# A change to a kernel

A Trainium2 kernel in raw Bass. Each change is traced through the code before it is run; then its result is given, and at the end why.

## The inputs

From the reference program:

~~~python
D_MODEL = 2048
BATCH = 1
SEQ = 256
DEPTH = 1
DEC_BATCH = 8
DEC_SEQ = 1
PAST_LEN = 2048
PAGE_SIZE = 128
S5_WIDTH = D_MODEL // 2
S5_GROUP = 16
S5_GROUPS = S5_WIDTH // S5_GROUP
S5_STATE = 64
HG_WIDTH = D_MODEL // 2
HG_HEAD_DIM = 128
HG_HEADS = HG_WIDTH // HG_HEAD_DIM
HG_CHUNK = 64
SPLIT_SIZES = (S5_WIDTH, HG_WIDTH, HG_WIDTH, HG_WIDTH, HG_WIDTH, D_MODEL, D_MODEL)
IN_COLS = sum(SPLIT_SIZES)
SPLIT_POINTS = tuple(np.cumsum(SPLIT_SIZES)[:-1].tolist())
N_GROUPS = 4
EXPERTS_PER_GROUP = 8
N_EXPERTS = N_GROUPS * EXPERTS_PER_GROUP
TOP_K = 2
D_EXPERT = 256
PLE_DIM = 256
DEEPNORM_ALPHA = (2 * DEPTH) ** 0.25
DEEPNORM_BETA = (8 * DEPTH) ** -0.25
LN_EPS = 1e-5
RMS_EPS = 1e-6
DT_MIN = 1e-3
DT_MAX = 1e-1
kernel_name = "s5_hgrn2_gated_parallel_hiermoe_decoder_step"
F32 = jnp.float32
~~~

The reference program's inputs, by name, type and shape:

~~~text
x_prompt: float32 [1, 256, 2048]
x_sample: float32 [8, 1, 2048]
p_prompt: float32 [1, 1, 256, 256]
p_sample: float32 [1, 8, 1, 256]
state_s5_re: float32 [1, 8, 64, 64]
state_s5_im: float32 [1, 8, 64, 64]
state_hgrn: float32 [1, 8, 8, 128, 128]
w_in: float32 [1, 2048, 9216]
s5_lambda_re: float32 [1, 64, 64]
s5_lambda_im: float32 [1, 64, 64]
s5_log_dt: float32 [1, 64]
s5_b_re: float32 [1, 64, 64, 16]
s5_b_im: float32 [1, 64, 64, 16]
s5_c_re: float32 [1, 64, 16, 64]
s5_c_im: float32 [1, 64, 16, 64]
s5_d: float32 [1, 1024]
s5_w_glu: float32 [1, 1024, 1024]
hg_lower_bounds: float32 [1, 1024]
hg_norm_gain: float32 [1, 128]
w_branch_a: float32 [1, 1024, 2048]
w_branch_b: float32 [1, 1024, 2048]
w_out: float32 [1, 2048, 2048]
ln1_gain: float32 [1, 2048]
ln1_bias: float32 [1, 2048]
w_group_router: float32 [1, 2048, 4]
b_group_router: float32 [1, 4]
w_expert_router: float32 [1, 2048, 32]
b_expert_router: float32 [1, 32]
w_exp_gate: float32 [1, 32, 2048, 256]
w_exp_up: float32 [1, 32, 2048, 256]
w_exp_down: float32 [1, 32, 256, 2048]
w_ple_proj: float32 [1, 256, 2048]
w_ple_gate: float32 [1, 2048, 2048]
ln2_gain: float32 [1, 2048]
ln2_bias: float32 [1, 2048]
~~~

## The kernel

This version passes the check below. Parts that the changes do not touch are left out, as marked.

~~~python
from contextlib import ExitStack
import numpy as np
import concourse.bass as bass
from concourse import mybir
F32 = mybir.dt.float32
F32R = mybir.dt.float32r
I32 = mybir.dt.int32
U32 = mybir.dt.uint32
ALU = mybir.AluOpType
ACT = mybir.ActivationFunctionType
AX_X = mybir.AxisListType.X
P = 128
# ... lines 13 to 31 left out
PLANS = [[[0, 1, 2, 3], [4, 5, 6, 7]] + QUADS[:2] + PAIRS[4:6] + QUADS[2:]] + [PAIRS] * 4
# ... lines 33 to 39 left out
TOK = [(0, 128), (128, 128), (256, 8)]
NORM_ORDER = (2, 0, 1)
LEVELS = [1, 2, 4, 8, 16, 32, 64]
C_ID, C_LT, C_IO, C_MJ, C_MC, C_MB, C_CS = 0, 128, 256, 384, 388, 390, 392
C_RS = 408
C_MASK = C_RS + 512
C_END = C_MASK + 8 * 128
def shape_constants():
    r = np.arange(128)
    c = np.zeros((128, C_END), np.float32)
    c[:, C_ID:C_ID + 128] = np.eye(128)
    c[:, C_LT:C_LT + 128] = r[:, None] < r[None, :]
    c[:, C_IO:C_IO + 128] = r[None, :]
    c[:, C_MJ:C_MJ + 4] = (r[:, None] // 32) == np.arange(4)
    c[:, C_MC:C_MC + 2] = ((r[:, None] // 16) % 2) == np.arange(2)
    c[:, C_MB:C_MB + 2] = (r[:, None] // 64) == np.arange(2)
    for h in range(HG):
        c[:, C_CS + h * HG + h] = 1.0 / 128
        c[h, C_RS + h * 128:C_RS + (h + 1) * 128] = 1.0
    c[:, C_MASK:C_MASK + 128] = np.eye(128)
    for n, w in enumerate(LEVELS):
        s, t = r[:, None], r[None, :]
        c[:, C_MASK + (n + 1) * 128:C_MASK + (n + 2) * 128] = (
            (s // (2 * w) == t // (2 * w)) & (s // w % 2 == 0) & (t // w % 2 == 1))
    return c
RD = 4
RH = 2
BLK_IN, BLK_GLU, BLK_BB, BLK_BA, BLK_O, BLK_END = 0, 18, 20, 24, 28, 32
N_IN, N_GLU, N_BB, N_BA, N_O, N_END = 0, 72, 76, 84, 92, 108
SPLIT_IN = 8
def is_split(n):
    return n < 4 * SPLIT_IN or n >= N_GLU
def split_count(n):
    return n if n <= 4 * SPLIT_IN else (4 * SPLIT_IN if n <= N_GLU else n - N_GLU + 4 * SPLIT_IN)
def build(nc, t, outs):
    base = (nc.sbuf_base + 63) // 64 * 64
    end = nc.sbuf_usable_end
    R_CONST = base
    R_XT = R_CONST + 17920
    R_Z = R_XT + KD * NT * 4
    ZSZ = KW * NT * 4
    R_GAB = R_Z + 5 * ZSZ
    R_RAW = R_GAB + 2 * KD * NT * 4
    R_HI = R_RAW + RD * 8192
    R_AR = R_HI + RH * 8192
    assert R_AR + 59520 <= end
    used_const = [R_CONST]
    def at(name, off, shape, dt=F32):
        return nc.alloc_sbuf_tensor_at(name, shape, dt, offset=off)
    def const(name, shape, dt=F32):
        size = 4
        for s in shape[1:]:
            size *= s
        off = used_const[0]
        used_const[0] = off + (size + 31) // 32 * 32
        assert used_const[0] <= R_XT, name
        return at(name, off, shape, dt)
    ident = const("ident", [P, 128])
    lowtri = const("lowtri", [P, 128])
    iota = const("iota", [P, 128])
    ones = const("ones", [P, 128])
    small = const("small", [P, 24])
    maskJ, maskC, maskB = small[:, 0:4], small[:, 4:6], small[:, 6:8]
    colsel = small[:, 8:24].rearrange("p (h m) -> p h m", h=HG)
    rowsel_at = used_const[0]
    rowsel = const("rowsel", [HG, HG, 128])
    masks_at = used_const[0]
    masks = const("masks", [P, 8, 128])
    dskip = const("dskip", [P, KW])
    gnorm = const("gnorm", [P, 1])
    lbraw = const("lbraw", [P, KW])
    lb = const("lb", [P, KW])
    oml = const("oml", [P, KW])
    sigtmp_at = used_const[0]
# ... lines 114 to 119 stand in the diff
    stats = const("stats", [P, 3, 4, 6])
    mv = const("mv", [P, 3, 2])
    rstd = const("rstd", [P, 3])
    nmr = const("nmr", [P, 3])
    XT = at("XT", R_XT, [P, KD, NT])
    U = at("U", R_Z, [P, KW, NT])
    Q = at("Q", R_Z + ZSZ, [P, KW, NT])
    FG = at("FG", R_Z + 2 * ZSZ, [P, KW, NT])
    IV = at("IV", R_Z + 3 * ZSZ, [P, KW, NT])
    G = at("G", R_Z + 4 * ZSZ, [P, KW, NT])
    GA = at("GA", R_GAB, [P, KD, NT])
    GB = at("GB", R_GAB + KD * NT * 4, [P, KD, NT])
    XH = at("XH", R_GAB, [P, KD, NT], F32R)
    XL = at("XL", R_GAB + KD * NT * 4, [P, KD, NT], F32R)
    raw = at("raw", R_RAW, [P, RD, 2048])
    lo = at("lo", R_RAW, [P, RD, 2048], F32R)
    hi = at("hi", R_HI, [P, RH, 2048], F32R)
    xtok = at("xtok", R_AR, [P, 3, D])
    Pr = at("Pr", R_AR, [P, NST, HALF])
    Pi = at("Pi", R_AR + 16384, [P, NST, HALF])
    BBT = at("BBT", R_AR + 32768, [P, 2, KW, 128])
    CT = at("CT", R_AR + 40960, [P, 2, KW, 128])
    wA = at("wA", R_AR + 49152, [P, 2, T])
    wB = at("wB", R_AR + 51200, [P, 2, T])
    ws = at("ws", R_AR + 53248, [P, 2, T])
    xst = at("xst", R_AR + 55296, [P, 2, 2, T])
    o = R_Z + 3 * ZSZ
    braw = at("braw", o, [P, 2, NST, 16])
    craw = at("craw", o + 4096, [P, 2, KW, 64])
    o = R_Z + 4 * ZSZ
    yblk = at("yblk", o, [P, 2, NST, 32])
    o = R_Z + ZSZ
    ptmp = at("ptmp", o, [P, NST, 64])
    o = R_Z + 2 * ZSZ
    bbz = at("bbz", o, [P, 2, NST, 16])
    btmp = at("btmp", o + 4096, [P, NST, 16])
    par = at("par", o + 6144, [P, 16, NST])
    o = R_AR + 49152
    parnat = at("parnat", o, [NST, 3, 128])
    snat = at("snat", o + 1536, [P, 2, 2, 128])
    dtn = at("dtn", o + 3584, [NST, 2])
    sT = at("sT", o + 3616, [P, 2, 256])
    ublk = at("ublk", o + 5664, [P, KW, 4, NB])
    st1 = at("st1", o + 6688, [P, 256])
    st2 = at("st2", o + 7712, [P, 256])
    assert o + 8736 <= R_AR + 59392
    PP = at("PP", R_AR, [P, HG, T])
    SS = at("SS", R_AR + 4096, [P, HG, T])
    kt = at("kt", R_AR + 8192, [P, 2, HG, T])
    qt = at("qt", R_AR + 16384, [P, 2, HG, T])
    Sc = at("Sc", R_AR + 24576, [P, HG, 2, 128])
    kk = at("kk", R_AR + 28672, [P, HG, NT])
    ktok = at("ktok", R_AR + 32896, [P, 2, HG, 128])
    vtok = at("vtok", R_AR + 36992, [P, 2, HG, 128])
    S0 = at("S0", R_AR + 41088, [P, HG, 128])
    stS = at("stS", R_AR + 43136, [P, 2, NB, 128])
    sktok = at("sktok", R_AR + 51328, [NB, HG * 128])
    svtok = at("svtok", R_AR + 53376, [NB, HG * 128])
    svblk = at("svblk", R_AR + 55424, [NB, NB, 128])
    Sf = at("Sf", R_AR + 4096, [P, HG, 128])
    O4 = at("O4", R_AR + 8192, [P, HG, NT])
    sq = at("sq", R_AR + 12448, [P, HG, NT])
    rr = at("rr", R_AR + 24576, [HG, 2, NT])
    YGH = at("YGH", R_AR, [P, KW, NT], F32R)
    YGL = at("YGL", R_AR + ZSZ, [P, KW, NT], F32R)
    YAH = at("YAH", R_AR + 2 * ZSZ, [P, KW, NT], F32R)
    YAL = at("YAL", R_AR + 3 * ZSZ, [P, KW, NT], F32R)
    YBH = at("YBH", R_AR + 4 * ZSZ, [P, KW, NT], F32R)
    YBL = at("YBL", R_AR + 5 * ZSZ, [P, KW, NT], F32R)
    MH = at("MH", R_Z + ZSZ, [P, KD, NT], F32R)
    ML = at("ML", R_Z + 3 * ZSZ, [P, KD, NT], F32R)
    htok = at("htok", R_AR, [P, 3, D])
    wrr = at("wrr", R_AR + 40960, [P, KD, 36])
    rbias = at("rbias", R_AR + 47104, [P, 36])
    pT = at("pT", R_AR + 50272, [P, 2, NT])
    ptok = at("ptok", R_AR + 52416, [P, 3, 256])
    HT = at("HT", R_XT, [P, KD, NT])
    plebuf = at("plebuf", sigtmp_at, [P, 4, NT])
    atok = at("atok", R_Z, [P, 3, D])
    hH = at("hH", R_AR + 24576, [P, 2, KD, 128], F32R)
    hL = at("hL", R_AR, [P, 2, KD, 128], F32R)
    hS = at("hS", R_AR + 52384, [P, KD, 128], F32R)
    assert R_AR + 52384 + 8192 <= end
    selm = at("selm", R_AR + 40960, [P, 2, 2, 256], F32R)
    sels = at("sels", R_AR + 45056, [P, 2, 256], F32R)
    SelT = at("SelT", R_AR + 47104, [P, 2, NT], F32R)
    outh = at("outh", R_AR + 16384, [P, 2, 512], F32R)
    outl = at("outl", R_AR + 20480, [P, 2, 512], F32R)
    Xg = at("Xg", R_Z + 24576, [P, KD, 256])
    mslot = [at(f"mslot{n}", off, [P, 2048]) for n, off in enumerate(
        [R_GAB + 8192 * q for q in range(4)] + [R_RAW + 8192 * q for q in range(4)] + [R_HI, R_HI + 8192])]
    gsil = at("gsil", masks_at, [P, FE])
    hid = at("hid", masks_at + 1024, [P, FE])
# ... lines 213 to 219 stand in the diff
    lnrow = at("lnrow", R_AR + 45568, [KD, 2, 128])
    wsum = at("wsum", R_AR + 46720, [P, 2, 36])
    wall = at("wall", R_AR + 47264, [P, 2, 36])
    diag = at("diag", sigtmp_at, [P, 2, NT])
    spread_ln = at("spread_ln", R_AR + 16384, [P, 2, NT])
    small_at = [rowsel_at]
    def router_small(name, shape, dt=F32):
        size = 4
        for x in shape[1:]:
            size *= x
        off = small_at[0]
        small_at[0] = off + (size + 31) // 32 * 32
        assert small_at[0] <= rowsel_at + 2048, name
        return at(name, off, shape, dt)
    logit = router_small("logit", [P, 3, 36])
    lg8 = router_small("lg8", [P, 3, 8])
    gmx = router_small("gmx", [P, 3, 8])
    gix = router_small("gix", [P, 3, 8], U32)
    gif = router_small("gif", [P, 3, 8])
    ing = router_small("ing", [P, 3, 8])
    emx = router_small("emx", [P, 3, 8])
    eix = router_small("eix", [P, 3, 8], U32)
    eif = router_small("eif", [P, 3, 8])
    gex = router_small("gex", [P, 3, 4])
    rsm = router_small("rsm", [P, 3, 8])
    ctmp = router_small("ctmp", [P, 3, 8])
    mem8 = router_small("mem8", [P, 2, 3, EPG])
    o = R_Z
    beats = at("beats", o, [P, NEXP - FIXED, NEXP - FIXED])
    key = at("key", o + 3200, [P, NEXP])
    place = at("place", o + 3328, [P, NEXP])
    whose = at("whose", o + 3456, [P, NEXP])
    total = at("total", o + 3584, [P, NEXP])
    choice = at("choice", o + 3712, [P, 2, 3, NEXP])
    spot = at("spot", o + 4480, [P, 2, 3, NEXP])
    spotid = at("spotid", o + 5248, [P, 2, 3])
    memn = at("memn", o + 5312, [P, 3, NEXP])
    over = at("over", o + 5696, [P, 6])
    inall = at("inall", o + 5728, [P, 3, NEXP])
    ln1 = const("ln1", [P, 2, KD])
    lnk = const("lnk", [P, 2, KD])
    warm = const("warm", [P, 1])
    oh = const("oh", [P, 3, GROUPS])
    mem = const("mem", [P, 3, NEXP])
    comb = const("comb", [P, 3, NEXP])
    rank = const("rank", [P, 3, NEXP])
    flagf = const("flagf", [P, 2])
    flag = const("flag", [P, 1], I32)
    order = const("order", [P, NEXP], I32)
    with ExitStack() as ctx:
        def sem(name):
            return ctx.enter_context(nc.semaphore(name))
        bank = [ctx.enter_context(nc.psum_tensor(f"bank{n}", [P, 512], F32)) for n in range(8)]
        s_const, s_id, s_vec = sem("const_loaded"), sem("identity_loaded"), sem("vectors_loaded")
        s_x = [sem("x_left_loaded"), sem("x_right_loaded")]
        s_par, s_bc = sem("s5_params_loaded"), sem("s5_bc_loaded")
        ln_ld, p_ld, r_ld, ln2_ld = sem("ln1_loaded"), sem("p_loaded"), sem("router_loaded"), sem("ln2_loaded")
        landed = [sem(f"chunk_landed{s}") for s in range(RD)]
        m_land = [sem(f"expert_chunk_landed{n}") for n in range(RM)]
        hi_done, lo_done, chunk_used = sem("high_done"), sem("low_done"), sem("chunk_used")
        acc_ready = sem("tile_summed")
        acc_read = [sem(f"bank{m}_read") for m in range(4)]
        sig_ready = sem("sigmoid_ready")
        misc_ready = sem("side_bank_ready")
        misc_read = {b: sem(f"side_bank{b}_read") for b in (4, 5, 6, 7)}
        chain = sem("vector_chain")
        xh_done, xt_done = sem("x_high_done"), sem("x_split_done")
        a_hi, a_lo, a_raw = sem("act_high"), sem("act_low"), sem("act_raw")
        s_ones = sem("ones_set")
        lb_diff, lb_exp = sem("lower_bound_diff"), sem("lower_bound_exp")
        dt_exp, dt_wide = sem("dt_exp"), sem("dt_wide")
        ang_ready, trig_done, abs_done = sem("angle_ready"), sem("trig_done"), sem("abs_done")
# ... lines 292 to 296 left out
        outT, st_out = sem("states_transposed"), sem("stores_done")
# ... lines 298 to 315 left out
        ple_sum, ple_sig = sem("ple_gate_summed"), sem("ple_sigmoid_done")
# ... lines 317 to 349 left out
        misc = {}
# ... lines 351 to 375 left out
        for rnd, plan in enumerate(PLANS):
            for g, experts in enumerate(plan):
# ... lines 378 to 385 left out
            down_places(rnd, len(plan) - 1)
# ... lines 387 to 399 left out
        def side_read(eng, name):
            n, b, use = misc[name]
# ... lines 402 to 413 left out
        def _(pe):
            ring = [4, 5, 6, 7]
            def side(name):
# ... lines 417 to 419 left out
                misc[name] = (len(misc), b, uses[b])
# ... lines 421 to 425 left out
            def mm(out, w, x, start, stop):
                return nc.tensor.matmul(out, w, x, start=start, stop=stop)
# ... lines 428 to 432 left out
            for k in range(KD):
# ... lines 434 to 436 left out
                for tt, (t0, tn) in enumerate(TOK):
                    last = nc.tensor.transpose(b[:, t0:t0 + tn], xtok[0:tn, tt, k * 128:(k + 1) * 128],
                                               ident[0:tn, 0:tn])
# ... lines 440 to 481 left out
            def hgrn(hg, p):
                H0 = hg * HG
                if p == 0:
                    for c in range(2):
                        b = side(("v", hg, c))
                        for hh in range(HG):
                            last = nc.tensor.transpose(b[:, hh * 128:(hh + 1) * 128],
                                                       IV[:, H0 + hh, c * 128:(c + 1) * 128], ident[:, :])
                        last.then_inc(misc_ready, 1)
                    pe.wait_ge(h_k, hg + 1)
                    for name, src, h0 in (("sv", IV, H0), ("sk", kk, 0)):
                        b = side((name, hg))
                        for hh in range(HG):
                            last = nc.tensor.transpose(b[0:NB, hh * 128:(hh + 1) * 128],
                                                       src[:, h0 + hh, T:NT], ident[:, :])
# ... lines 497 to 513 left out
                if p == 8:
                    pe.wait_ge(h_kts, hg + 1)
                    for c in range(2):
                        b = side(("k", hg, c))
                        for hh in range(HG):
                            last = nc.tensor.transpose(b[:, hh * 128:(hh + 1) * 128],
                                                       kt[:, 0, hh, c * 128:(c + 1) * 128], ident[:, :])
# ... lines 521 to 565 left out
            for c in range(N_GLU):
                if c == 1:
                    pe.wait_ge(dt_wide, 1)
                    b = side("par")
                    for i in range(3):
                        last = nc.tensor.transpose(b[:, 32 * i:32 * i + 32], parnat[:, i, :],
                                                   ident[0:32, 0:32])
                    last.then_inc(misc_ready, 1)
                if c == 5 or c == 6:
                    pe.wait_ge(blk_ready, c - 4)
                    for ri in range(2):
                        for half in range(2):
                            b = side((c, ri, half))
                            for q in range(4):
                                k = half * 4 + q
                                last = nc.tensor.transpose(
                                    b[:, q * 128:(q + 1) * 128],
                                    yblk[:, ri].rearrange("p t c -> p (t c)")[:, k * 128:(k + 1) * 128],
                                    ident[:, :])
                            last.then_inc(misc_ready, 1)
                if c == 7:
                    b = side("s")
                    for q in range(4):
                        last = nc.tensor.transpose(b[:, q * 128:(q + 1) * 128], snat[:, q // 2, q % 2, :],
                                                   ident[:, :])
# ... lines 591 to 614 left out
                if c == S5_END:
# ... lines 616 to 619 left out
                    for ri in range(2):
                        last = nc.tensor.transpose(b[0:NST, ri * 128:(ri + 1) * 128], fin[:, ri, :],
                                                   ident[:, :])
                    last.then_inc(misc_ready, 1)
                    b = side("xso")
                    for q in range(4):
                        last = nc.tensor.transpose(b[:, q * 128:(q + 1) * 128],
                                                   xs[:, q // 2, (q % 2) * 128:(q % 2 + 1) * 128], ident[:, :])
# ... lines 628 to 658 left out
            for k in range(2):
                for tt, (t0, tn) in enumerate(TOK):
                    last = nc.tensor.transpose(b2[k][:, t0:t0 + tn], ptok[0:tn, tt, k * 128:(k + 1) * 128],
                                               ident[0:tn, 0:tn])
# ... lines 663 to 665 left out
            for i in range(2):
                last = nc.tensor.transpose(b[:, i * KD:(i + 1) * KD], lnrow[:, i, :], ident[0:KD, 0:KD])
# ... lines 668 to 678 left out
            def to_tokens(name, src, ready):
                def go(j):
                    pe.wait_ge(ready, j + 1)
                    for tt, (t0, tn) in enumerate(TOK):
                        b = side((name, j, tt))
                        for q in range(4):
                            last = nc.tensor.transpose(b[0:tn, q * 128:(q + 1) * 128],
                                                       src[:, 4 * j + q, t0:t0 + tn], ident[:, :])
# ... lines 687 to 690 left out
            def logits_by_token():
                b = side("log")
                pe.wait_ge(logT_read, 1)
                for tt, (t0, tn) in enumerate(TOK):
                    last = nc.tensor.transpose(b[0:tn, tt * 36:(tt + 1) * 36], logT[:, t0:t0 + tn],
                                               ident[0:36, 0:36])
# ... lines 697 to 757 left out
            def ple_tokens(cb):
                pe.wait_ge(ple_mul, 4 * cb + 4)
                for tt, (t0, tn) in enumerate(TOK):
                    b = side(("ple", cb, tt))
                    for q in range(4):
                        last = nc.tensor.transpose(b[0:tn, q * 128:(q + 1) * 128], plebuf[:, q, t0:t0 + tn],
                                                   ident[:, :])
# ... lines 765 to 771 left out
            def rest(j):
                for tt, (t0, tn) in enumerate(TOK):
                    b = side(("rest", j, tt))
                    for q in range(4):
                        last = nc.tensor.transpose(b[0:tn, q * 128:(q + 1) * 128], HT[:, 4 * j + q, t0:t0 + tn],
                                                   ident[:, :])
                    last.then_inc(misc_ready, 1)
            def slots(rnd, g):
# ... lines 780 to 785 left out
                for tt, (t0, tn) in enumerate(TOK):
                    last = nc.tensor.transpose(b[:, t0:t0 + tn], sel[tt], ident[0:tn, 0:tn])
# ... lines 788 to 867 left out
            def down(rnd, g, after=None):
                ne = len(PLANS[rnd][g])
                width = 128 // ne
                stored(("hid", rnd, g))
                for h, (n0, n1) in enumerate(pieces(rnd, g)):
                    if after is not None and h:
                        for nb in range(*pieces(rnd, g)[h - 1]):
                            after(nb)
                    slot = [m_at["d", rnd, g, h, i] for i in range(ne)]
                    for i in range(ne):
                        m_landed(pe, slot[i])
                    for nb in range(n0, n1):
                        banks_free(nb)
                        for j in range(2):
                            for i in range(ne):
                                rows = slice(width * i, width * (i + 1))
                                at_ = (j * (n1 - n0) + nb - n0) * 512
                                last = mm(bank[nb][rows, :], hidT[:, j, rows],
                                          mslot[slot[i] % RM][:, at_:at_ + 512], j == 0, j == 1)
                                if nb == n1 - 1 and j == 1:
                                    last.then_inc(m_used, 1)
                if after is not None:
                    for nb in range(*pieces(rnd, g)[-1]):
                        after(nb)
                downs[0] += 1
            def turn(rnd, g):
                b = side(("hid", rnd, g))
                pe.wait_ge(hid_done, first_group[rnd] + g + 1)
                for j in range(2):
                    last = nc.tensor.transpose(b[:, j * 128:(j + 1) * 128], hid[:, j * 128:(j + 1) * 128],
                                               ident[:, :])
                last.then_inc(misc_ready, 1)
            def expert_round(rnd):
                groups = len(PLANS[rnd])
                if rnd == 0:
                    ring[:] = [5, 6, 7]
                else:
                    for u in range(8):
                        gather(rnd, 0, u)
                for g in range(groups):
                    nxt = next_block(rnd, g)
                    def between(s):
                        if g >= 2 and s < 2:
                            scatter(rnd, g - 2, 2 * s)
                            scatter(rnd, g - 2, 2 * s + 1)
                        if (rnd, g) == (0, REST_AT):
                            rest(s)
                        if (rnd, g, s) == (0, 0, 1):
                            counts()
                        if nxt is not None:
                            gather(rnd, nxt, 2 * s)
                            gather(rnd, nxt, 2 * s + 1)
                        if s == 2:
                            slots(rnd, g)
                        if (rnd, g, s) == (0, 0, 2):
                            spread_scalars()
                        if (rnd, g, s) == (0, groups - 1, 3):
                            norm_rows(0)
                        if rnd == 0 and g in PLE_AT:
                            for kq in PLE_SLICE.get(s, ()):
                                ple_gate(PLE_AT[g], kq)
                            if s == 3:
                                ple_projection(PLE_AT[g])
                    gate_up(rnd, g, between)
                    if g:
                        down(rnd, g - 1)
                    if rnd == 0 and g in PLE_AT:
                        ple_tokens(PLE_AT[g])
                    turn(rnd, g)
                for nb in range(4):
                    scatter(rnd, groups - 2, nb)
                down(rnd, groups - 1, lambda nb: scatter(rnd, groups - 1, nb))
            def norm_rows(again):
# ... lines 941 to 948 stand in the diff
            with pe.If(more > 0):
                for rnd in range(1, len(PLANS)):
                    expert_round(rnd)
                norm_rows(1)
        @block.sync
        def _(sp):
            cc = t["consts"]
            def small_inputs():
                for i, n in enumerate(("s5_b_re", "s5_b_im")):
                    sp.dma_start(braw[:, i], t[n][0].rearrange("(t g) n c -> (g n) t c", g=2)).then_inc(s_bc, 16)
                for i, n in enumerate(("s5_c_re", "s5_c_im")):
                    sp.dma_start(craw[:, i], t[n][0].rearrange("(k g) c n -> (g c) k n", g=8)).then_inc(s_bc, 16)
                for i, n in enumerate(("state_s5_re", "state_s5_im")):
                    sp.dma_start(snat[:, i], t[n][0].rearrange("(r b) (t g) n -> (b t) r (g n)", r=2, g=2)).then_inc(
                        s_bc, 16)
                with nc.allow_non_contiguous_dma(reason="three short vectors, a feature on each partition"):
                    sp.dma_start(dskip[:, :], t["s5_d"][0].rearrange("(k p) -> p k", p=P)).then_inc(s_vec, 16)
                    sp.dma_start(lbraw[:, :], t["hg_lower_bounds"][0].rearrange("(k p) -> p k", p=P)).then_inc(
                        s_vec, 16)
                    sp.dma_start(gnorm[:, :], t["hg_norm_gain"][0].rearrange("(k p) -> p k", p=P)).then_inc(s_vec, 16)
                sp.dma_start(lowtri[:, :], cc[:, C_LT:C_LT + 128]).then_inc(s_const, 16)
                sp.dma_start(iota[:, :], cc[:, C_IO:C_IO + 128]).then_inc(s_const, 16)
                sp.dma_start(small[:, :], cc[:, C_MJ:C_MJ + 24]).then_inc(s_const, 16)
                sp.dma_start(rowsel[:, :, :], cc[0:HG, C_RS:C_RS + 512].rearrange("p (h n) -> p h n", h=HG)).then_inc(
                    s_const, 16)
                sp.dma_start(masks[:, :, :], cc[:, C_MASK:C_END].rearrange("p (h n) -> p h n", h=8)).then_inc(
                    s_const, 16)
            for i in range(2):
                cs = slice(i * D // 2, (i + 1) * D // 2)
                sp.dma_start(xtok[:, 0:2, cs], t["x_prompt"][0][:, cs].rearrange("(t p) d -> p t d", p=P)).then_inc(
                    s_x[i], 32)
                sp.dma_start(xtok[0:NB, 2, cs], t["x_sample"].rearrange("b a d -> (b a) d")[:, cs]).then_inc(
                    s_x[i], 16)
            sp.dma_start(ident[:, :], cc[:, C_ID:C_ID + 128]).then_inc(s_id, 16)
            sp.dma_start(dtn[:, :], t["s5_log_dt"][0].rearrange("(t g) -> t g", g=2)).then_inc(s_par, 16)
            for i, n in enumerate(("s5_lambda_re", "s5_lambda_im")):
                sp.dma_start(parnat[:, i, :], t[n][0].rearrange("(t g) n -> t (g n)", g=2)).then_inc(s_par, 16)
            sp.wait_ge(s_x[0], 48)
            for n in range(N_END):
                if n == 1:
                    small_inputs()
                    sp.wait_ge(s_x[1], 48)
                if n == 2:
                    sp.wait_ge(landed[0], 16)
                if n >= RD:
                    sp.wait_ge(chunk_used, n - RD + 1)
                c = chunk(n)
                sp.dma_start(raw[:, n % RD, :].rearrange("p (k n) -> p k n", k=c.shape[1]), c).then_inc(
                    landed[n % RD], 16)
            def slot_free(c):
                if c >= RM:
                    sp.wait_ge(m_used, c - RM + 1)
                elif c < 4:
                    sp.wait_ge(a_lo, 9)
                elif c < 8:
                    sp.wait_ge(chunk_used, N_END - RD + c - 4 + 1)
                else:
                    sp.wait_ge(chunk_used, N_END - RH + c - 8 + 1)
            def ple_load(cb, kqs):
                for kq in kqs:
                    c = m_at["pg", cb, kq]
                    slot_free(c)
                    sp.dma_start(mslot[c % RM].rearrange("p (k n) -> p k n", k=4),
                                 t["w_ple_gate"][0].rearrange("(k p) n -> p k n", p=P)[
                                     :, 4 * kq:4 * kq + 4, cb * 512:(cb + 1) * 512]).then_inc(m_land[c % RM], 16)
                if 3 in kqs:
                    c = m_at["pp", cb]
                    slot_free(c)
                    sp.dma_start(mslot[c % RM][:, 0:1024].rearrange("p (k n) -> p k n", k=2),
                                 t["w_ple_proj"][0].rearrange("(k p) n -> p k n", p=P)[
                                     :, :, cb * 512:(cb + 1) * 512]).then_inc(m_land[c % RM], 16)
            def expert_round(rnd):
                plan = PLANS[rnd]
                number = {}
                def expert(g, i):
                    e = plan[g][i]
                    return bass.ds(e if e < FIXED else number[g][i], 1)
                def gate_up_load(g, s):
                    for i in range(len(plan[g])):
                        c = m_at["g", rnd, g, s, i]
                        slot_free(c)
                        for half, name in enumerate(("w_exp_gate", "w_exp_up")):
                            src = t[name][0, expert(g, i)].rearrange("o (p k) f -> p (o k) f", p=P)
                            dst = mslot[c % RM][:, 1024 * half:1024 * (half + 1)]
                            sp.dma_start(dst.rearrange("p (k f) -> p k f", k=4),
                                         src[:, 4 * s:4 * s + 4, :]).then_inc(m_land[c % RM], 16)
                def down_load(g):
                    for h, (n0, n1) in enumerate(pieces(rnd, g)):
                        for i in range(len(plan[g])):
                            c = m_at["d", rnd, g, h, i]
                            slot_free(c)
                            src = t["w_exp_down"][0, expert(g, i)].rearrange("o (j p) d -> p (o j) d", p=P)
                            dst = mslot[c % RM][:, 0:1024 * (n1 - n0)]
                            sp.dma_start(dst.rearrange("p (j d) -> p j d", j=2),
                                         src[:, :, 512 * n0:512 * n1]).then_inc(m_land[c % RM], 16)
                for g in range(len(plan)):
                    if plan[g][0] >= FIXED:
                        sp.wait_ge(order_ready, 1)
                        number[g] = [sp.value_load(order[0:1, e:e + 1], min_val=0, max_val=NEXP - 1)
                                     for e in plan[g]]
                    for s in range(4):
                        gate_up_load(g, s)
                        if rnd == 0 and g in PLE_AT:
# ... lines 1052 to 1062 stand in the diff
                for tt, (t0, tn) in enumerate(TOK):
                    dst = outs[0][0, t0:t0 + tn, :] if tt < 2 else outs[1].rearrange("b a d -> (b a) d")
                    for half in range(2 if tt < 2 else 1):
                        cs = slice(1024 * half, 1024 * (half + 1)) if tt < 2 else slice(0, D)
                        sp.wait_ge(f_out, 6 * again + (2 * tt + half + 1 if tt < 2 else 6))
                        sp.dma_start(dst[:, cs], ynorm[0:tn, tt, cs]).then_inc(y_out, 16)
            store_rows(0)
            sp.wait_ge(flag_ready, 1)
            more = sp.value_load(flag[0:1, 0:1], min_val=0, max_val=1)
            with sp.If(more > 0):
                sp.wait_ge(y_out, 80)
                for rnd in range(1, len(PLANS)):
                    expert_round(rnd)
                store_rows(1)
                sp.wait_ge(y_out, 160)
            sp.wait_ge(y_out, 80)
        @block.gpsimd
        def _(pool):
            def state_view(x, h):
                return x[0, :, h].rearrange("b k v -> k b v")
            for k in range(KD):
                side_read(pool, ("x", k))
                nc.gpsimd.tensor_tensor(XL[:, k, :], XT[:, k, :], XH[:, k, :].bitcast(F32),
                                        ALU.subtract).then_inc(xt_done, 1)
            pool.wait_ge(trig_done, 3)
            for n, w in enumerate(LEVELS[:-1]):
                cr = Pr[:, :, w - 1:w].to_broadcast([P, NST, w])
                ci = Pi[:, :, w - 1:w].to_broadcast([P, NST, w])
                for i, (dst, x, y, op) in enumerate(((Pr, cr, ci, ALU.subtract), (Pi, ci, cr, ALU.add))):
                    tmp = ptmp[:, :, 0:w]
                    new = dst[:, :, w:2 * w]
                    nc.gpsimd.tensor_tensor(tmp, Pr[:, :, 0:w], x, ALU.mult).then_inc(tab_part, 1)
                    nc.gpsimd.tensor_tensor(new, Pi[:, :, 0:w], y, ALU.mult).then_inc(tab_part, 1)
                    pool.wait_ge(tab_part, 4 * n + 2 * i + 2)
                    nc.gpsimd.tensor_tensor(new, tmp, new, op).then_inc(tab_done, 2)
                    pool.wait_ge(tab_done, 4 * n + 2 * i + 2)
            pool.wait_ge(outT, 1)
            for ri in range(2):
                pool.dma_start(outs[2 + ri].rearrange("a b (t g) n -> (a b t) (g n)", g=2),
                               finT[:, ri, :]).then_inc(st_out, 16)
            pool.wait_ge(outT, 2)
            for ri in range(2):
                pool.dma_start(outs[5 + ri][0].rearrange("(r b) (t g) n -> (b t) r (g n)", r=2, g=2),
                               xs[:, ri, :].rearrange("p (r n) -> p r n", r=2)).then_inc(st_out, 16)
            pool.wait_ge(xt_used, NST)
            for h in range(2):
                pool.dma_start(stS[:, h % 2], state_view(t["state_hgrn"], h)).then_inc(h_stq[h % 2], 16)
            for h in range(HEADS):
                hg, hh = divmod(h, HG)
                pool.wait_ge(h_new, h + 1)
                pool.dma_start(state_view(outs[7], h), stS[:, h % 2]).then_inc(h_sto[h % 2], 16)
                if h + 2 < HEADS:
                    pool.wait_ge(misc_ready, misc[("o", hg, hh)][0] + 1)
                    pool.wait_ge(h_sto[h % 2], 16 * (h // 2 + 1))
                    pool.dma_start(stS[:, h % 2], state_view(t["state_hgrn"], h + 2)).then_inc(h_stq[h % 2], 16)
                if hh == HG - 1:
                    pool.wait_ge(h_fin, hg + 1)
                    pool.dma_start(outs[4][0, 0, hg * HG:(hg + 1) * HG].rearrange("h k v -> k h v"),
                                   Sf[:, :, :]).then_inc(st_out, 16)
            pool.wait_ge(a_lo, 3)
            pool.dma_start(ptok[:, 0:2, :], t["p_prompt"][0, 0].rearrange("(t p) c -> p t c", p=P)).then_inc(
                p_ld, 16)
            pool.dma_start(ptok[0:NB, 2, :], t["p_sample"][0].rearrange("b a c -> (b a) c")).then_inc(p_ld, 32)
            pool.wait_ge(chunk_used, N_BA)
            with nc.allow_non_contiguous_dma(reason="router columns, a feature on each partition"):
                pool.dma_start(wrr[:, :, 0:4], t["w_group_router"][0].rearrange("(k p) g -> p k g", p=P)).then_inc(
                    r_ld, 16)
                pool.dma_start(wrr[:, :, 4:36],
                               t["w_expert_router"][0].rearrange("(k p) g -> p k g", p=P)).then_inc(r_ld, 16)
            pool.dma_start(rbias[:, 0:4], t["b_group_router"].to_broadcast([P, 4])).then_inc(r_ld, 16)
            pool.dma_start(rbias[:, 4:36], t["b_expert_router"].to_broadcast([P, 32])).then_inc(r_ld, 16)
# ... lines 1134 to 1139 stand in the diff
                nc.gpsimd.memset(sels[:, buf, :].bitcast(F32), 0.0).then_inc(zeroed, 1)
            pool.wait_ge(flag_ready, 1)
            for tt in range(3):
                nc.gpsimd.memset(atok[:, tt, :], 0.0).then_inc(zeroed, 1)
            pool.wait_ge(st_out, 16 * 6)
            for i in range(2):
                pool.wait_ge(h_sto[i], 16 * 4)
        @block.scalar
        def _(act):
            def side(name):
                n, b, use = misc[name]
                act.wait_ge(misc_ready, n + 1)
                return bank[b], misc_read[b]
            for k in range(KD):
                b, read = side(("x", k))
                nc.scalar.activation(XH[:, k, :], b[:, 0:NT], ACT.Copy).then_inc(xh_done, 1)
            act.wait_ge(s_par, 48)
            nc.scalar.activation(dtn[:, :], dtn[:, :], ACT.Exp).then_inc(dt_exp, 1)
            def high(n):
                s = split_count(n)
                act.wait_ge(landed[n % RD], 16 * (n // RD + 1))
                if s >= RH:
                    prev = n - RH if n - RH >= N_GLU or n < N_GLU else 4 * SPLIT_IN - RH + (n - N_GLU)
                    act.wait_ge(chunk_used, prev + 1)
                nc.scalar.activation(hi[:, s % RH, :], raw[:, n % RD, :], ACT.Copy).then_inc(hi_done, 1)
            def hgrn(hg, p):
                if p == 0:
                    for n, name in enumerate((("v", hg, 0), ("v", hg, 1), ("sv", hg), ("sk", hg))):
                        b, read = side(name)
                        if n < 2:
                            nc.scalar.activation(vtok[:, n].rearrange("p h v -> p (h v)"), b[:, :],
                                                 ACT.Copy).then_inc(read, 1)
                        else:
                            nc.scalar.activation((svtok, sktok)[n - 2][:, :], b[0:NB, :], ACT.Copy).then_inc(
                                read, 1)
                if p == 8:
                    for c in range(2):
                        b, read = side(("k", hg, c))
                        nc.scalar.activation(ktok[:, c].rearrange("p h v -> p (h v)"), b[:, :],
                                             ACT.Copy).then_inc(read, 1)
                if p == 9:
                    b, read = side(("S", hg, 0))
                    nc.scalar.activation(S0[:, :, :].rearrange("p h v -> p (h v)"), b[:, :],
                                         ACT.Copy).then_inc(read, 1)
                if 11 <= p <= 14:
                    hh = p - 11
                    b, read = side(("o", hg, hh))
                    nc.scalar.activation(O4[:, hh, :], b[:, 0:NT], ACT.Copy)
                    nc.scalar.activation(sq[:, hh, :], b[:, 0:NT], ACT.Square).then_inc(read, 1)
                if p == 14:
                    act.wait_ge(h_ms, hg + 1)
                    nc.scalar.activation(rr[:, 1, :], rr[:, 0, :], ACT.Sqrt).then_inc(h_sqrt, 1)
            high(0)
            for c in range(N_GLU):
                blk = c // 4
                if c + 1 < 4 * SPLIT_IN:
                    high(c + 1)
                if c == 1:
                    act.wait_ge(ang_ready, 1)
                    nc.scalar.activation(par[:, 5], par[:, 4], ACT.Abs).then_inc(abs_done, 1)
                    nc.scalar.activation(par[:, 3], par[:, 3], ACT.Exp).then_inc(trig_done, 1)
                    act.wait_ge(lb_diff, 1)
                    nc.scalar.activation(lbraw[:, :], lbraw[:, :], ACT.Exp).then_inc(lb_exp, 1)
                if c == 2:
                    act.wait_ge(ang_ready, 2)
                    nc.scalar.activation(Pi[:, :, 0], par[:, 4], ACT.Sin).then_inc(trig_done, 1)
                    nc.scalar.activation(Pr[:, :, 0], par[:, 5], ACT.Sin).then_inc(trig_done, 1)
                if c == 5 or c == 6:
                    for ri in range(2):
                        for half in range(2):
                            b, read = side((c, ri, half))
                            dst = (BBT, CT)[c - 5][:, ri, half * 4:half * 4 + 4, :].rearrange("p k n -> p (k n)")
# ... lines 1212 to 1246 left out
            act.wait_ge(st_out, 16 * 6)
# ... lines 1248 to 1310 left out
            def ple_sigmoid(cb):
                if cb:
                    act.wait_ge(misc_ready, misc["ple", cb - 1, 2][0] + 1)
# ... lines 1314 to 1337 left out
            def store(rnd, g):
                for nb in range(4):
                    down_done(act, rnd, g, nb)
                    if nb >= 2:
                        act.wait_ge(misc_ready, misc["sc", rnd, g, nb - 2, 2][0] + 1)
                    elif first_group[rnd] + g:
                        act.wait_ge(misc_ready, misc[("sc", *group_before(rnd, g), nb + 2, 2)][0] + 1)
# ... lines 1345 to 1401 left out
        def _(dve):
# ... lines 1403 to 1410 left out
            def side(name):
                n, b, use = misc[name]
# ... lines 1413 to 1642 left out
            def spread(hg, hh):
                side_read(dve, ("sv", hg))
                v.tensor_tensor(svblk[:, :, :],
                                svtok[:, hh * 128:(hh + 1) * 128].unsqueeze(1).to_broadcast([NB, NB, 128]),
                                ident[0:NB, 0:NB].unsqueeze(2).to_broadcast([NB, NB, 128]),
                                ALU.mult).then_inc(h_blk, 1)
            def hgrn(hg, p):
                H0 = hg * HG
                if p == 0:
# ... lines 1652 to 1663 left out
                    if hg:
                        dve.wait_ge(st_out, 16 * 5)
# ... lines 1666 to 1942 left out
            def select(rnd, blk):
                plan = PLANS[rnd]
                groups = BLOCKS[rnd][blk]
                if blk >= 2:
                    dve.wait_ge(misc_ready, misc["cg", rnd, BLOCKS[rnd][blk - 2][-1]][0] + 1)
                n, width = 128 * len(groups), 128 // len(plan[groups[0]])
                ne = n // width
                buf, es = blk % 2, slice(plan[groups[0]][0], plan[groups[0]][0] + ne)
# ... lines 1951 to 2065 left out
            def diagonals():
                for i, scalar in enumerate((rstd, nmr)):
                    for tt, (t0, tn) in enumerate(TOK):
                        last = v.tensor_scalar(diag[0:tn, i, t0:t0 + tn], ident[0:tn, 0:tn], scalar[0:tn, tt:tt + 1],
# ... lines 2070 to 2075 left out
            def h_lows():
                dve.wait_ge(h_high, 3)
                dve.wait_ge(misc_ready, misc["ga", 0, 0, 7][0] + 1)
# ... lines 2079 to 2106 left out
            def ple_add(cb):
                for tt, (t0, tn) in enumerate(TOK):
                    b, read = side(("ple", cb, tt))
                    cs = slice(cb * 512, (cb + 1) * 512)
                    v.tensor_tensor(atok[0:tn, tt, cs], atok[0:tn, tt, cs], b[0:tn, :], ALU.add).then_inc(read, 1)
                for tt in range(3):
                    side_read(dve, ("ple", cb, tt))
# ... lines 2114 to 2158 left out
            def expert_round(rnd):
                groups = len(PLANS[rnd])
                if rnd:
# ... lines 2162 to 2167 left out
                    dve.wait_ge(misc_ready, misc["cg", rnd - 1, len(PLANS[rnd - 1]) - 1][0] + 1)
# ... lines 2169 to 2255 left out
_INS = ["x_prompt", "x_sample", "p_prompt", "p_sample", "state_s5_re", "state_s5_im", "state_hgrn", "w_in",
# ... lines 2257 to 2259 left out
        "w_exp_up", "w_exp_down", "w_ple_proj", "w_ple_gate", "ln2_gain", "ln2_bias"]
# ... lines 2261 to 2275 left out
~~~

## The check

Each version is built for the chip and then run in the instruction-level simulator with its race detector on. The run must end, and the outputs must be finite and agree with the reference within bounds. A version can fail by a data race, a semaphore race, a deadlock, NaN or inf, wrong values, a read of memory that it has not written, or a refusal by the build. The simulator fills memory that was never written with NaN and refuses most reads of bytes that still belong to an earlier tile. The race detector takes semaphore waits and drains, with what follows from them, as order. Queue order serves between TensorE's matmuls and transposes, except in the row-tile case below; on another engine it does not order a compute instruction's write after an earlier compute instruction's read, whatever the distance. It also counts as data races, when nothing orders them, two engines on one PSUM bank and 32-partition quadrant, reads included; two matmuls from different row tiles of one tiling mode into one bank and quadrant; and two Pool instructions in which different Q7 cores both read or both write the same 16 partitions, the cores being counted from each operand's start partition. A wait on an engine's compute instruction covers its earlier compute instructions. Most reads of SBUF or PSUM bytes last written under another tensor's name are refused, padding included.

## Change 1, to the kernel above

~~~diff
--- before.py
+++ after.py
@@ -114,6 +114,7 @@
     sigtmp = const("sigtmp", [P, 2, NT])
     xs = const("xs", [P, 2, 256])
     fin = const("fin", [P, 2, NST])
+    finT_at = used_const[0]
     finT = const("finT", [NST, 2, 128])
     ab = const("ab", [P, 2, NST])
     mag = const("mag", [P, NST])
@@ -213,7 +214,7 @@
     hidT = at("hidT", masks_at + 2048, [P, 2, 128])
     combg = at("combg", masks_at + 3072, [P, 2])
     ln2 = at("ln2", R_Z + 24576, [P, 2, D])
-    ln2row = at("ln2row", sigtmp_at, [8, 512])
+    ln2row = at("ln2row", finT_at, [16, 256])
     ynorm = at("ynorm", R_GAB, [P, 3, D])
     logT = at("logT", R_Z + 40960, [36, NT])
     wrb = at("wrb", R_AR + 43264, [P, KD, 36])
@@ -941,8 +942,10 @@
                 pe.wait_ge(ln2_ld, 32)
                 for r in range(8):
                     b = side(("row", again, r))
-                    mm(b[:, :], ident[0:8, r:r + 1].to_broadcast([8, 128]), ln2row[:, :], True, True).then_inc(
-                        misc_ready, 1)
+                    for q in range(2):
+                        last = mm(b[:, q * 256:(q + 1) * 256], ident[0:16, 2 * r + q:2 * r + q + 1].to_broadcast([16, 128]),
+                                  ln2row[:, :], True, True)
+                    last.then_inc(misc_ready, 1)
             expert_round(0)
             pe.wait_ge(flag_ready, 1)
             more = pe.value_load(flag[0:1, 0:1], min_val=0, max_val=1)
@@ -1052,11 +1055,6 @@
                             ple_load(PLE_AT[g], PLE_SLICE.get(s, ()))
                     if g:
                         down_load(g - 1)
-                    if rnd == 0 and g == len(plan) - 1:
-                        sp.wait_ge(misc_ready, misc["ple", 3, 2][0] + 1)
-                        for i, n in enumerate(("ln2_gain", "ln2_bias")):
-                            sp.dma_start(ln2row[4 * i:4 * i + 4, :], t[n][0].rearrange("(r n) -> r n", r=4)).then_inc(
-                                ln2_ld, 16)
                 down_load(len(plan) - 1)
             expert_round(0)
             def store_rows(again):
@@ -1134,6 +1132,9 @@
             for i, n in enumerate(("ln1_gain", "ln1_bias")):
                 pool.dma_start(ln1[:, i, :], t[n][0].rearrange("(p k) -> p k", p=P)).then_inc(ln_ld, 16)
                 pool.dma_start(lnrow[:, i, :], t[n][0].rearrange("(k p) -> k p", p=P)).then_inc(ln_ld, 16)
+            pool.wait_ge(st_out, 16 * 4)
+            for i, n in enumerate(("ln2_gain", "ln2_bias")):
+                pool.dma_start(ln2row[8 * i:8 * i + 8, :], t[n][0].rearrange("(r n) -> r n", r=8)).then_inc(ln2_ld, 16)
             pool.wait_ge(chunk_used, N_END)
             nc.gpsimd.memset(hS[:, :, :].bitcast(F32), 0.0).then_inc(zeroed, 1)
             for buf in range(2):
~~~

### Trace

Step 1. The hunks in order.
- Hunk 1 records `finT_at = used_const[0]` just before `finT = const("finT", [NST, 2, 128])`.
- Hunk 2 moves `ln2row` from `sigtmp_at`, `[8, 512]`, to `finT_at`, `[16, 256]`.
- Hunk 3 makes each `norm_rows` row two matmuls into the halves of one side bank, with one `misc_ready` increment.
- Hunk 4 removes the sync engine's wait on `misc["ple", 3, 2]` and its two `ln2row` loads.
- Hunk 5 adds, on the Pool queue, `pool.wait_ge(st_out, 16 * 4)` and two loads into `ln2row`, each adding 16 to `ln2_ld`.

Step 2. Space and aliasing. NST is 32 (64 groups, two per tile), so `finT` takes 2·128·4 = 1024 bytes on partitions 0..31. `ln2row` takes 256·4 = 1024 bytes on partitions 0..15, so it lies inside `finT`. The constant area does not grow, since `finT_at` only copies a cursor.
Does `plebuf` reach these bytes? It starts at `sigtmp_at` and takes 4·264·4 = 4224 bytes. `sigtmp` takes 2·264·4 = 2112, `xs` 2048 and `fin` 256, all multiples of 32, so `finT` starts 4416 bytes after `sigtmp_at`. `plebuf` ends at 4224, which is 192 bytes short. `diag` ends at 2112. The printed aliases on `masks_at` and `rowsel_at` stay inside their own tensors. The old `ple` wait protected `plebuf`'s bytes, and `ln2row` no longer lies there.

Step 3. Who uses `finT`? The Pool queue reads it in `pool.dma_start(outs[2 + ri]..., finT[:, ri, :]).then_inc(st_out, 16)` after `pool.wait_ge(outT, 1)`. Its on-chip writer stands among left-out lines, with `outT` as the printed signal to the DMA. The new loads must come after both reads have completed.

Step 4. Does `st_out >= 64` mean that the two `finT` reads are finished? The semaphore receives six increments of 16: two from `finT`, two from `xs` and two from `Sf` (hg 0 and 1). All six are issued on the Pool queue before the new wait. The DMA page of the Trainium skill says that completion is not ordered by issue, and that a shared semaphore can be filled by a later DMA. Taken alone, 64 could be made up of partial counts, those of `xs` and `Sf` among them, while one `finT` read is still open. The suspicion is a real one, so other orders have to be sought.

Step 5. The first other order is on the scalar queue. `act.wait_ge(st_out, 16 * 6)` follows the `for c in range(N_GLU)` loop at body level. The total is exactly 96, so that wait needs all six stores. The printed loop calls `high(c + 1)` only while c + 1 < 32, so the `high` parts of chunks from N_GLU = 72 on, which `is_split` includes, belong after that loop. Their exact calls stand in left-out lines.
Before the new wait the Pool queue passes `pool.wait_ge(chunk_used, N_BA)`, with N_BA = 84. Chunks 72 to 83 are split, so their use by the tensor engine depends on the scalar engine's `hi`. The chain is six stores complete, scalar wait, `hi`, matmul, `chunk_used` at 84, Pool.

Step 6. A second order exists for the first five stores. In the vector engine's `hgrn`, `if hg:` leads to `dve.wait_ge(st_out, 16 * 5)`. The sixth store waits for `pool.wait_ge(h_fin, hg + 1)` with hg = 1, that is `h_fin >= 2`. While the sixth is not issued, only five increments exist, so 80 means that all five have landed, both `finT` reads among them. The line that raises `h_fin` is left out, so this route supports Step 5 and does not replace it.

Step 7. Is the wait of 64 then a semaphore race? By Step 5 all six increments precede it and nothing printed clears `st_out`. The value is already 96 on arrival, so the wait decides nothing. The later `pool.wait_ge(st_out, 16 * 6)` stays exact. Nor can it hang, because its six increments come from DMAs issued earlier on the same queue.

Step 8. The new loads. `t[n][0].rearrange("(r n) -> r n", r=8)` splits 2048 values into 8 rows of 256. i = 0 fills partitions 0..7 with the gain and i = 1 fills 8..15 with the bias. Each destination is `[8, 256]` fp32 in SBUF with no cast, which a plain DMA from the Pool queue may carry. The two write all 16·1024 bytes under the name `ln2row`, so no `finT` byte is read through the new name. Total on `ln2_ld` is 32, and `pe.wait_ge(ln2_ld, 32)` needs both in full. No partial count is used.

Step 9. Can the loads come too late? They sit after waits the Pool queue already had and before its `chunk_used, N_END` wait. They need nothing from the expert rounds. `norm_rows(0)` runs at the last group with s = 3, far later. `norm_rows(1)` finds 32 still there, and no printed line writes the bytes again.

Step 10. The matmuls.
- r = 0: q = 0 selects `ident[0:16, 0:1]`, so partition row 0 (gain 0..255) goes to columns 0..255. q = 1 selects column 1, gain 256..511, into columns 256..511. Old row 0 was gain 0..511, which is the same.
- r = 3: rows 6 and 7, gain 1536..2047.
- r = 4: rows 8 and 9, bias 0..511.
- r = 7: rows 14 and 15, bias 1536..2047, and the slice end 16 is inside `ident`.

The contraction is 16 on both operands, both start at partition 0, and the output is `[128, 256]` in one bank.

Step 11. Both matmuls pass start = True. Does the second destroy the first half? The PSUM page of the Trainium skill says that the first-matmul flag clears only the bits of the bank, never the data, and that packing results into one bank this way is harmless where nothing accumulates. Here every matmul is a complete group on disjoint columns, so the first half keeps its values.
`last.then_inc(misc_ready, 1)` is on the second. Matmuls finish in program order, so a consumer waiting on it sees both halves. There is one increment per `side` call, so the numbering in `misc` holds.

Step 12. The removed block. The sync queue loses one wait, and the remaining loads of `expert_round` there are held by `slot_free(c)` on `m_used`, `a_lo` or `chunk_used`, and the stores in `store_rows` by `f_out`. No increment was lost, since `ln2_ld` still gets 32.

Step 13. Weighing. The riskiest access is the DMA into `ln2row` over `finT`. Its own wait of 64 would be too weak alone, but `act.wait_ge(st_out, 16 * 6)`, carried by `pool.wait_ge(chunk_used, N_BA)`, closes it. Some risk remains in the left-out lines of that chain. The row arithmetic, the bank use and the counts agree, so the forecast is a pass.

Verdict before the run: it passes the check (chance of passing: 87 in 100).

### Result

The version passed the check. It also gave the right result on a Trainium2 chip.

## Why change 1 passed

A near version failed with a data race:

~~~text
RaceCondition: Single-core race (core 0)
WRITE(plebuf_138) without proper synchronization with prior op WRITE(ln2row_164) that updates ln2_loaded to 16, but this WRITE only waited on ln2_loaded >= 0. The prior op is SDMA packets on SWDGE queue 0 (qPoolDynamic) engines 0,1,2,3 (#32 on engine 0).
Prior Instruction I-24913 :  PL DMACopy wait:S[stores_done]>=64 out=[dt.float32@ln2row_164_set:[[512, 4], [1, 512]]] in=[dt.float32@in_ln2_gain_set:[[512, 4], [1, 512]]] queue=qPoolDynamic mode=Copy oob_is_err=True cce_op=AluOpType.bypass single_packet=False ant_dge_precooked=False  update:S[ln2_loaded]+=16
[cut]
~~~

From that version to this one:

~~~diff
--- before.py
+++ after.py
@@ -113,7 +113,7 @@
     sigtmp_at = used_const[0]
     sigtmp = const("sigtmp", [P, 2, NT])
-    xs_at = used_const[0]
     xs = const("xs", [P, 2, 256])
     fin = const("fin", [P, 2, NST])
+    finT_at = used_const[0]
     finT = const("finT", [NST, 2, 128])
     ab = const("ab", [P, 2, NST])
@@ -215,5 +215,5 @@
     combg = at("combg", masks_at + 3072, [P, 2])
     ln2 = at("ln2", R_Z + 24576, [P, 2, D])
-    ln2row = at("ln2row", xs_at, [8, 512])
+    ln2row = at("ln2row", finT_at, [16, 256])
     ynorm = at("ynorm", R_GAB, [P, 3, D])
     logT = at("logT", R_Z + 40960, [36, NT])
@@ -943,6 +943,8 @@
                 for r in range(8):
                     b = side(("row", again, r))
-                    mm(b[:, :], ident[0:8, r:r + 1].to_broadcast([8, 128]), ln2row[:, :], True, True).then_inc(
-                        misc_ready, 1)
+                    for q in range(2):
+                        last = mm(b[:, q * 256:(q + 1) * 256], ident[0:16, 2 * r + q:2 * r + q + 1].to_broadcast([16, 128]),
+                                  ln2row[:, :], True, True)
+                    last.then_inc(misc_ready, 1)
             expert_round(0)
             pe.wait_ge(flag_ready, 1)
@@ -1133,5 +1135,5 @@
             pool.wait_ge(st_out, 16 * 4)
             for i, n in enumerate(("ln2_gain", "ln2_bias")):
-                pool.dma_start(ln2row[4 * i:4 * i + 4, :], t[n][0].rearrange("(r n) -> r n", r=4)).then_inc(ln2_ld, 16)
+                pool.dma_start(ln2row[8 * i:8 * i + 8, :], t[n][0].rearrange("(r n) -> r n", r=8)).then_inc(ln2_ld, 16)
             pool.wait_ge(chunk_used, N_END)
             nc.gpsimd.memset(hS[:, :, :].bitcast(F32), 0.0).then_inc(zeroed, 1)
~~~

The easiest place to break was the placement of `ln2row`. The change drops the sync queue's wait on `misc["ple", 3, 2]`, which in the passing kernel held the loads until the last `plebuf` tokens had been transposed, and issues the loads early on the Pool queue. Their bytes must therefore lie outside `plebuf`.

They do: `plebuf` takes 4·264·4 = 4224 bytes from `sigtmp_at`. `sigtmp` (2112), `xs` (2048) and `fin` (256) put `finT_at` at 4416, a gap of 192 bytes. The `[16, 256]` shape needs 1024 bytes a partition, exactly `finT`'s size.

The near version put `ln2row` at `xs_at`, byte 2112, with `[8, 512]`, so bytes 2112 to 4160, inside `plebuf` slices q = 2 and 3. Its message names that pair: a write of `plebuf` that waited only on `ln2_loaded >= 0`, after the Pool DMA write of `ln2row`. The deciding rule is that a later write of bytes that a DMA writes must be ordered after the DMA's completion, by semaphore waits or drains, with what follows from them; the message shows no such order.

Reuse of `finT` is probably ordered by `act.wait_ge(st_out, 16 * 6)` or `dve.wait_ge(st_out, 16 * 5)`, since both chains run partly through left-out lines; the new wait of 64 alone would not prove both reads finished.

The trace in hindsight. The forecast was right. Step 2 decided it: `finT` starts 4416 bytes after `sigtmp_at` and `plebuf` ends at 4224, so the pair of the near message cannot overlap here. Steps 5 and 6 rested on left-out lines, namely the calls of `high` for chunks from 72 on and the increment of `h_fin`; step 7's "already 96 on arrival" rests on step 5. The pass settles that the checker finds the `finT` reads ordered before the new loads, without showing which chain does it. It also settles the doubt of step 11 about two start matmuls in one bank.

To carry over. When a load is moved earlier and its old wait removed, add up in bytes every tensor aliased over the new destination, and check that each such tensor's last access is ordered before the load and that none is written between the load and its last reader.
